# A change to a kernel

A Trainium2 kernel in raw Bass. Each change is traced through the code before it is run; then its result is given, and at the end why.

## The inputs

From the reference program:

~~~python
D_MODEL = 2048
BATCH = 1
SEQ = 1024
DEPTH = 1
CHUNK = 64
EPS = 1e-6
NEG_INF = -1e30
A_HEADS = 6
A_DK = 128
A_DV = 128
A_QF = A_HEADS * A_DK
A_WIDTH = A_HEADS * A_DV
B_HEADS = 5
B_DH = 128
B_WIDTH = B_HEADS * B_DH
B_PREV_CHUNKS = 8
B_BAND = B_PREV_CHUNKS + 1
REL_CLIP = 128
C_HEADS = 5
C_DK = 64
C_DV = 128
C_QK = C_HEADS * C_DK
C_WIDTH = C_HEADS * C_DV
ROPE_BASE = 10000.0
D_MIX = A_WIDTH + B_WIDTH + C_WIDTH
SPLIT_SIZES = (A_QF, A_QF, A_WIDTH, A_WIDTH,
               B_WIDTH, B_WIDTH, B_WIDTH, B_WIDTH,
               C_QK, C_QK, C_WIDTH, C_WIDTH)
D_IN = 2 * A_QF + 2 * A_WIDTH + 4 * B_WIDTH + 2 * C_QK + 2 * C_WIDTH
kernel_name = "hybrid_hgrn2_bandattn_retention"
_drawn_inputs = setup_inputs
def setup_inputs(seed: int = 0) -> dict:
    key = jax.random.key(seed)
    ks = jax.random.split(key, 8)
    x = jax.random.normal(ks[0], (BATCH, SEQ, D_MODEL), jnp.float32)
    w_in = jax.random.normal(ks[1], (DEPTH, D_MODEL, D_IN), jnp.float32) * D_MODEL ** -0.5
    norm_gain = 1.0 + 0.05 * jax.random.normal(ks[2], (DEPTH, D_MODEL), jnp.float32)
    lb_logits = 0.5 * jax.random.normal(ks[3], (DEPTH, A_QF), jnp.float32)
    hgrn_norm_gain = 1.0 + 0.05 * jax.random.normal(ks[4], (DEPTH, A_DV), jnp.float32)
    rel_bias = 0.1 * jax.random.normal(ks[5], (DEPTH, B_HEADS, 2 * REL_CLIP + 1), jnp.float32)
    w_out = jax.random.normal(ks[6], (DEPTH, D_MIX, D_MODEL), jnp.float32) * D_MIX ** -0.5
    final_gain = 1.0 + 0.05 * jax.random.normal(ks[7], (D_MODEL,), jnp.float32)
    return {"x": x, "w_in": w_in, "norm_gain": norm_gain, "lb_logits": lb_logits,
            "hgrn_norm_gain": hgrn_norm_gain, "rel_bias": rel_bias, "w_out": w_out,
            "final_gain": final_gain}
def setup_inputs(seed=0):
    import zlib
    import numpy as np
    out = dict(_drawn_inputs(seed))
    spreads = {}
    factors = {'hgrn_norm_gain': 3.414, 'rel_bias': 29.628}
    for name, (base, spread) in spreads.items():
        noise = np.random.default_rng([zlib.crc32(name.encode()), seed]).standard_normal(out[name].shape)
        drawn = base * np.exp(spread * noise) if base else spread * noise
        out[name] = __import__('jax').numpy.asarray(drawn.astype(out[name].dtype))
    for name, factor in factors.items():
        out[name] = (out[name] * factor).astype(out[name].dtype)
    return out
~~~

## The kernel

This version passes the check below. Parts that the changes do not touch are left out, as marked.

~~~python
from contextlib import ExitStack
import numpy as np
import concourse.bass as bass
from concourse import mybir
F32 = mybir.dt.float32
F32R = mybir.dt.float32r
I8 = mybir.dt.int8
ALU = mybir.AluOpType
ACT = mybir.ActivationFunctionType
AX_X = mybir.AxisListType.X
P = 128
D_MODEL, SEQ = 2048, 1024
KB = D_MODEL // P
GRAN = 4
NG = KB // GRAN
RAW = 2
BLK = SEQ // P
HALF = 512
# ... lines 19 to 21 left out
A_HEADS, A_DK = 6, 128
B_HEADS, B_DH, B_BAND = 5, 128, 5
C_HEADS, C_DK = 5, 64
REL = 2 * 128 + 1
BAND = B_BAND * P
B0, C0 = A_HEADS, A_HEADS + B_HEADS
UNITS = A_HEADS + B_HEADS + C_HEADS
# ... lines 29 to 35 stand in the diff
WIDE = 2
A_M0, A_M1 = 6, 7
A_PARTS = 5
B_M0, B_M1 = 1 + BLK, 2 * BLK
C_M0, C_M1 = 3, 3
M0_B, M1_B = A_HEADS * A_M0, A_HEADS * A_M1
M0_C, M1_C = M0_B + B_HEADS * B_M0, M1_B + B_HEADS * B_M1
PARTS_C = A_HEADS * A_PARTS
M0_O = M0_C + C_HEADS * C_M0
def shape_tables():
# ... lines 46 to 53 left out
    half = C_DK // 2
# ... lines 55 to 59 left out
    for h in range(C_HEADS):
        lg = np.log1p(-np.exp2(-5.0 - h))
        rel = t[None, :] - t[:, None]
        dec[h, :, 0:P] = np.where(rel >= 0, np.exp(lg * np.maximum(rel, 0)), 0.0)
        dec[h, :, P:2 * P] = np.exp(lg * (t + 1.0))[None, :]
        dec[h, :, 2 * P] = np.exp(lg * (P - 1 - t))
# ... lines 66 to 72 stand in the diff
        def sb(name, shape, dt=F32):
# ... lines 74 to 81 stand in the diff
        arena = sb("arena", [P, 16, SEQ])
        rstd = sb("rstd", [P, SEQ])
        ident = sb("ident", [P, P])
        ones = sb("ones", [P, P], F32R)
# ... lines 86 to 89 left out
        fgain_sb = sb("fgain_sb", [P, KB])
# ... lines 91 to 100 left out
        def arr(n):
            return arena[:, n, :]
# ... lines 103 to 108 left out
        T1, T2, T3, GATE, VT, V, Y = range(7)
        Q, K, B, LV0, LV1, SC, ST, KDT, QE = range(7, 16)
        BQ, BK, BP0, BP1, BT0, BT1, BIAS = range(7, 14)
        CQK, CK, CQD, CSC, CST, CKT, CCOS, CSIN, CDEC = range(7, 16)
        LV = [LV0, LV1]
        bias = arena[:, BIAS, 0:BAND]
# ... lines 115 to 122 stand in the diff
        gain_in = sem("gain_in")
        x_in = [sem(f"x_in{n}") for n in range(4)]
        w_in = [sem(f"w_in{n}") for n in range(NG)]
        w_hi_done = sem("w_hi_done")
        w_split = sem("w_split")
        w_used = sem("w_used")
        tile_evicted = sem("tile_evicted")
        half_done = sem("half_done")
        filled = [sem("mix0_filled"), sem("mix1_filled")]
# ... lines 132 to 135 left out
        sq_ready = sem("sq_ready")
        sq_added = sem("sq_added")
        ss_ready = sem("ss_ready")
# ... lines 139 to 179 left out
        y_ready = sem("y_ready")
        y_stored = sem("y_stored")
# ... lines 182 to 191 left out
        c_cos = sem("c_cos")
        c_sin = sem("c_sin")
        c_rot = sem("c_rot")
# ... lines 195 to 207 stand in the diff
        YS = [T3, CCOS, CSIN, VT]
        @block.sync
        def _(sp):
            def load_x(d):
                if d >= 4:
                    sp.wait_ge(h_lo, d - 3)
                    sp.wait_ge(sq_ready, d - 3)
                sp.dma_start(arr(XS[d % 4]), xT[d]).then_inc(x_in[d % 4], 16)
            def load_w(g):
                for q in range(NG):
                    sp.wait_ge(w_split, g * NG + (q + 1 - RAW))
                    sp.dma_start(w_raw[q % RAW][:], w[g, :, q]).then_inc(w_in[q], 16)
# ... lines 220 to 232 left out
            sp.dma_start(ident[:], ident_d).then_inc(const_in, 16)
            sp.dma_start(level_f32, level_d).then_inc(const_in, 16)
            sp.dma_start(start_f32, start_d).then_inc(const_in, 16)
            sp.dma_start(fgain_sb[:], fgain).then_inc(const_in, 16)
            sp.dma_start(hgain_sb[:], hgain).then_inc(const_in, 16)
            sp.dma_start(lb_all[:, 3, :], lbl).then_inc(const_in, 16)
            sp.dma_start(relrow, relb).then_inc(const_in, 16)
            for d in range(4, KB):
# ... lines 241 to 255 stand in the diff
            nc.gpsimd.memset(eps_sb[:], EPS).then_inc(ones_ready, 1)
            pool.wait_ge(ones_ready, 2)
            nc.gpsimd.tensor_tensor(ones[:], ones_f32, ones_f32, ALU.mult).then_inc(ones_ready, 1)
            pool.wait_ge(ones_ready, 3)
            def split_w(g, first=False):
                for q in range(NG):
                    pool.wait_ge(w_in[q], 16 * g + 16)
                    if not first:
                        pool.wait_ge(w_used, g * NG + (q + 1 - NG))
                    nc.gpsimd.tensor_tensor(pool_pad[:], eps_sb[:], eps_sb[:], ALU.mult)
                    nc.gpsimd.tensor_scalar(w_hi[q][:], w_raw[q % RAW][:], 1.0, None,
                                            ALU.mult).then_inc(w_hi_done, 1)
                    pool.wait_ge(w_hi_done, g * NG + q + 1)
# ... lines 269 to 276 stand in the diff
                pass
            def project(g, pair, free, stages):
                pe.wait_ge(tile_evicted, free)
                for q in range(NG):
                    pe.wait_ge(w_split, g * NG + q + 1)
                    for kk in range(GRAN):
                        k = q * GRAN + kk
                        for wt, mv in ((w_hi, mv_hi), (w_hi, mv_lo), (w_lo, mv_hi)):
                            for half in range(2):
                                cols = slice(half * HALF, half * HALF + HALF)
                                last = nc.tensor.matmul(
                                    prj[pair][:, cols], wt[q][:, kk, :], mv[:, k, cols],
                                    start=(k == 0 and wt is w_hi and mv is mv_hi),
                                    stop=(k == KB - 1 and wt is w_lo))
                    last.then_inc(w_used, 1)
                    stages[q]()
            def project_pair(g, pairs, hi, lo, after_granule=(), before_last=nothing):
                steps = [(t, k) for k in range(KB - GRAN) for t in range(2)]
                steps += [(t, k) for t in range(2) for k in range(KB - GRAN, KB)]
                for t, k in steps:
                    s, kk = 2 * (k // GRAN) + t, k % GRAN
                    if (t, k) == (1, KB - GRAN):
                        before_last()
                    if t == 0:
                        pe.wait_ge(hi, k + 1)
                    if kk == 0:
                        pe.wait_ge(w_split, g * NG + s + 1)
                    for wt, mv in ((w_hi, mv_hi), (w_lo, mv_hi), (w_hi, mv_lo)):
                        if t == 0 and mv is mv_lo:
                            pe.wait_ge(lo, k + 1)
                        for half in range(2):
                            cols = slice(half * HALF, half * HALF + HALF)
                            last = nc.tensor.matmul(
                                prj[pairs[t]][:, cols], wt[s % NG][:, kk, :], mv[:, k, cols],
                                start=(k == 0 and wt is w_hi and mv is mv_hi),
                                stop=(k == KB - 1 and mv is mv_lo))
                    if kk == GRAN - 1:
# ... lines 314 to 335 stand in the diff
            def transposes(n, src, wait, value, before):
                pe.wait_ge(const_in, 112)
                pe.wait_ge(wait, value)
                fill(n, before)
                for c in range(BLK):
                    last = nc.tensor.transpose(mixb(n)[:, c, :], blocks(src)[:, c, :], ident[:])
                last.then_inc(filled[n], 1)
# ... lines 343 to 348 left out
            def a_diag(u, half):
                def stage():
                    cols = slice(half * HALF, half * HALF + HALF)
# ... lines 352 to 407 left out
            def sum_squares(n, use, half, before):
                def stage():
                    cols = slice(half * HALF, half * HALF + HALF)
# ... lines 411 to 491 left out
            def c_ss(i, half):
                return sum_squares(0, PARTS_C + 2 * i, half, M0_C + C_M0 * i + 2)
# ... lines 494 to 501 left out
            none8 = [nothing] * 8
            def ones_product(cols):
                return nc.tensor.matmul(mix[0][:, cols], ones[:].bitcast(F32), rstd[:, cols], start=True,
                                        stop=True)
# ... lines 506 to 537 left out
            def c_unit(i, late, pair):
                g = TC + 3 * i
                project(g, pair, g - 1, late[0:4])
                project(g + 1, 1 - pair, g, none8[0:4])
                project(g + 2, pair, g + 1, [c_vtr_k(i), c_scores(i), c_state(i), nothing])
# ... lines 543 to 553 left out
            project(TC, 0, TC - 1, b_late(B_HEADS - 1)[0:4])
            project(TC + 1, 1, TC, b_late(B_HEADS - 1)[4:8])
            project(TC + 2, 0, TC + 1, [nothing, c_vtr_k(0), c_scores(0), c_state(0)])
            with pe.Fori(0, C_HEADS // 2) as j:
# ... lines 558 to 577 stand in the diff
                pass
            def exp(out, src, **kw):
                return nc.scalar.activation(out, src, ACT.Exp, **kw)
            def ln(out, src, **kw):
                return nc.scalar.activation(out, src, ACT.Ln, **kw)
            def inv_rms(src, dst, count, log_done):
                act.wait_ge(ones_ready, 2)
                ln(dst, src, scale=1.0 / count, bias=eps_sb[:, 0:1]).then_inc(*log_done[0:2])
                act.wait_ge(log_done[0], log_done[2])
                return exp(dst, dst, scale=-0.5)
# ... lines 588 to 599 left out
            def store_y(u):
                act.wait_ge(y_ready, u + 1)
                act.dma_start(y_dram[u], arr(Y)).then_inc(y_stored, 16)
# ... lines 603 to 655 left out
            def norm(m, gate, n_o, o_fills, n_ss, ss_fills, first_used, middle=nothing,
                     between=nothing, dst=T1, stored=0):
# ... lines 658 to 703 left out
            def c_unit(i, first_y=nothing, early_y=nothing, middle_y=nothing, late_y=nothing):
                act.wait_ge(y_ready, C0 + i)
                act.dma_start(dec, dec_d[i]).then_inc(cdec_in, 16)
                act.wait_ge(tile_evicted, TC + 3 * i + 1)
                for t1 in (0, C_DK):
                    t2, end = t1 + C_DK // 2, t1 + C_DK
                    nc.scalar.activation(arena[t1:t2, T1, :], arena[t2:end, CQK, :], ACT.Copy,
                                         scale=-1.0).then_inc(c_partner, 1)
                    nc.scalar.activation(arena[t2:end, T1, :], arena[t1:t2, CQK, :],
                                         ACT.Copy).then_inc(c_partner, 1)
                act.wait_ge(c_rot, i + 1)
                act.wait_ge(c_zeroed, 2)
                nc.scalar.activation(arena[0:C_DK, CK, :], arena[C_DK:P, CQK, :], ACT.Copy,
                                     scale=C_DK ** -0.5).then_inc(c_k, 1)
                first_y()
                copy_v(M0_C + C_M0 * i + 1)
                early_y()
# ... lines 721 to 755 stand in the diff
                                     ident[C_DK:P, None, :].to_broadcast([P - C_DK, BLK, P]), ACT.Copy,
                                     scale=0.0).then_inc(c_zeroed, 1)
# ... lines 758 to 781 stand in the diff
                pass
            tt = nc.vector.tensor_tensor
            ts = nc.vector.tensor_scalar
            stt = nc.vector.scalar_tensor_tensor
            def evict(g, pair, dst):
                dve.wait_ge(w_used, NG * g + NG)
                return tt(arr(dst), prj[pair][:], rstd[:], ALU.mult)
            def silu_evict(g, pair, m):
                evict(g, pair, T1).then_inc(tile_evicted, 1)
                dve.wait_ge(tile_evicted, g + 1)
# ... lines 792 to 796 left out
            def states(m, n, rows, st, fills, decay):
                dve.wait_ge(filled[n], fills)
                for c in range(BLK - 1):
                    cur = blocks(st)[0:rows, c + 1, :]
                    inc = mixb(n)[0:rows, c, :]
                    if c == 0:
                        new = nc.vector.tensor_copy(cur, inc)
                    else:
                        dve.wait_ge(state_ready, (BLK - 2) * m + c)
                        new = stt(out=cur, in0=blocks(st)[0:rows, c, :], scalar=decay(c), in1=inc,
# ... lines 807 to 812 left out
            for d in range(KB):
# ... lines 814 to 820 left out
                else:
                    dve.wait_ge(sq_added, d)
                    total = rstd if d == KB - 1 else mix[1]
# ... lines 824 to 979 left out
            def finish_y(u, m, gate, n, o_drain, scale, use, middle=nothing, between=nothing):
                part_low(arr(T2)[:, 0:HALF], use)
                middle()
                part_low(arr(T2)[:, HALF:SEQ], use + 1)
                between()
                scale_y(u, m, gate, n, o_drain, scale, T1)
# ... lines 986 to 1010 left out
            def b_unit(i, first=False):
# ... lines 1012 to 1022 left out
                dve.wait_ge(y_stored, 16 * (B0 + i) + 16)
# ... lines 1024 to 1030 left out
                silu_finish(2 * A_HEADS + i, GATE, 1.0)
                dve.wait_ge(silu_done, 2 * A_HEADS + i + 1)
                dve.wait_ge(drained[1], M1_B + B_M1 * (i + 1))
                tt(arr(Y), arr(Y), arr(GATE), ALU.mult).then_inc(y_ready, 1)
# ... lines 1035 to 1047 stand in the diff
                evict(g, pair, CQK).then_inc(tile_evicted, 1)
                dve.wait_ge(tile_evicted, g + 1)
                tt(arr(T2), arr(CQK), arr(CCOS), ALU.mult).then_inc(c_cos, 1)
                dve.wait_ge(c_partner, 4 * i + 4)
                tt(arr(T3), arr(T1), arr(CSIN), ALU.mult).then_inc(c_sin, 1)
                dve.wait_ge(c_cos, i + 1)
                dve.wait_ge(c_sin, i + 1)
                tt(arr(CQK), arr(T2), arr(T3), ALU.add).then_inc(c_rot, 1)
                dve.wait_ge(c_rot, i + 1)
                dve.wait_ge(cdec_in, 16 * i + 16)
                tt(blocks(CQD), blocks(CQK), dec[:, None, P:2 * P].to_broadcast([P, BLK, P]),
                   ALU.mult).then_inc(c_qd, 1)
                evict(g + 1, 1 - pair, VT).then_inc(tile_evicted, 1)
                dve.wait_ge(filled[1], M1_C + C_M1 * i + 1)
                ts(arena[:, CKT, 0:BLK * C_DK].rearrange("p (c k) -> p c k", c=BLK),
                   mixb(1)[:, :, C_DK:P], dec[:, 2 * P:2 * P + 1], C_DK ** -0.5, ALU.mult,
                   ALU.mult).then_inc(drained[1], 1)
                dve.wait_ge(filled[1], M1_C + C_M1 * i + 2)
# ... lines 1066 to 1137 stand in the diff
    aq, af, ai, ag, bq, bk, bv, bg, cq, ck, cv, cg = [int(n) for n in at[:-1]]
    cols = []
    for h in range(A_HEADS):
        cols += [np.arange(s + P * h, s + P * h + P) for s in (af, aq, ai, ag)]
    for h in range(B_HEADS):
        cols += [np.arange(s + P * h, s + P * h + P) for s in (bq, bk, bv, bg)]
    for h in range(C_HEADS):
        cols += [np.arange(s + C_DK * h, s + C_DK * h + C_DK) for s in (cq, ck)]
        cols += [np.arange(s + P * h, s + P * h + P) for s in (cv, cg)]
# ... lines 1147 to 1157 stand in the diff
            "relb": np.ascontiguousarray(rel_bias[0]),
            "fgain": np.ascontiguousarray(final_gain.reshape(KB, P).T)}
def kernel(**inputs):
# ... lines 1161 to 1167 left out
    out = nc.dram_tensor("outT", (KB, P, SEQ), F32, kind="ExternalOutput").ap()
# ... lines 1169 to 1172 left out
~~~

## The check

Each version is built for the chip and then run in the instruction-level simulator with its race detector on. The run must end, and the outputs must be finite and agree with the reference within bounds. A version can fail by a data race, a semaphore race, a deadlock, NaN or inf, wrong values, a read of memory that it has not written, or a refusal by the build. The simulator fills memory that was never written with NaN and refuses most reads of bytes that still belong to an earlier tile.

## Change 1, to the kernel above

~~~diff
--- before.py
+++ after.py
@@ -29,7 +29,25 @@
 TB = 4 * A_HEADS
 TC = TB + 4 * B_HEADS
 TO = TC + 3 * C_HEADS
-TILES = TO + D_MODEL // P
+W0 = NG * TO
+PAIRS, HK = D_MODEL // P // 2, KB // 2
+A11, A12, A21, A22 = range(4)
+B11, B12, B21, B22 = (0, 0), (0, 1), (1, 0), (1, 1)
+C11, C12, C21, C22 = (0, 0), (0, 1), (1, 0), (1, 1)
+PRODUCTS = [
+    ((A11,), 1, (B12, B22), -1, ((C12, 1), (C22, 1))),
+    ((A22,), 1, (B21, B11), -1, ((C11, 1), (C21, 1))),
+    ((A11, A22), 1, (B11, B22), 1, ((C11, 1), (C22, 1))),
+    ((A21, A22), 1, (B11,), 1, ((C21, 1), (C22, -1))),
+    ((A11, A12), 1, (B22,), 1, ((C12, 1), (C11, -1))),
+    ((A21, A11), -1, (B11, B12), 1, ((C22, 1),)),
+    ((A12, A22), -1, (B21, B22), 1, ((C11, 1),)),
+]
+STEPS = PAIRS * len(PRODUCTS)
+OPEN = 4
+GRANULES = 2 * STEPS
+RAWS = 8
+YSLOTS = 4
 LEVELS = [64, 32, 16, 8, 4, 2, 1]
 NL = len(LEVELS)
 NM = NL - 1
@@ -66,7 +84,7 @@
         dec[h, :, 2 * P + 1] = np.exp(lg * P)
     return {"ident": ident, "level": level, "start": start,
             "rot": np.stack([cos, sin]), "dec": dec}
-def build(nc, xT, w, gain, lbl, hgain, relb, fgain, ident_d, level_d, start_d, rot_d, dec_d, outT):
+def build(nc, xT, w, wo, gain, lbl, hgain, relb, fgain, ident_d, level_d, start_d, rot_d, dec_d, outT):
     y_dram = nc.dram_tensor("y_scratch", (UNITS, P, SEQ), F32, kind="Internal").ap()
     rel_dram = nc.dram_tensor("rel_scratch", (B_HEADS, BAND + P), F32, kind="Internal").ap()
     with ExitStack() as ctx:
@@ -74,8 +92,13 @@
             return ctx.enter_context(nc.sbuf_tensor(name, shape, dt))
         def sem(name):
             return ctx.enter_context(nc.semaphore(name))
+        at = (nc.sbuf_base + 31) // 32 * 32
+        row = 4 * SEQ
         mv_hi = sb("mv_hi", [P, KB, SEQ], F32R)
         mv_lo = sb("mv_lo", [P, KB, SEQ], F32R)
+        raws = nc.alloc_sbuf_tensor_at("raws", [P, RAWS, HALF], F32, offset=at + HK * row)
+        total = nc.alloc_sbuf_tensor_at("total", [P, SEQ], F32, offset=at + (HK + RAWS // 2) * row)
+        y_in = nc.alloc_sbuf_tensor_at("y_in", [P, YSLOTS, SEQ], F32, offset=at + (KB + HK) * row)
         w_raw = [sb(f"w_raw{q}", [P, GRAN, P]) for q in range(RAW)]
         w_hi = [sb(f"w_hi{q}", [P, GRAN, P], F32R) for q in range(NG)]
         w_lo = [sb(f"w_lo{q}", [P, GRAN, P], F32R) for q in range(NG)]
@@ -115,8 +138,21 @@
         BP, BT = [BP0, BP1], [BT0, BT1]
         dec = arena[:, CDEC, 0:2 * P + 2]
         scan_mask = sb("scan_mask", [P, HALF], I8)
+        def half(n):
+            return slice(n * HALF, n * HALF + HALF)
+        def slot(mv, j, i):
+            return mv[:, 4 * (j % 2) + i // 2, half(i % 2)]
+        def raw_buf(m):
+            return raws[:, m % RAWS, :].rearrange("p (k t) -> p k t", k=GRAN)
+        def y_buf(idx, n):
+            return y_in[:, idx % YSLOTS, half(n)]
+        ACC = [7, 8, 12, 15, 9, 10, 11, 5, 2, 4, 13, 14, 0, 1, 3, 6]
+        def acc(p, c):
+            return arena[:, ACC[2 * p + c[0]], half(c[1])]
         prj = [ctx.enter_context(nc.psum_tensor(f"prj{n}", [P, SEQ], F32)) for n in range(2)]
         mix = [ctx.enter_context(nc.psum_tensor(f"mix{n}", [P, SEQ], F32)) for n in range(2)]
+        def bank(s):
+            return prj[1 - (s // 2) % 2][:, half(s % 2)]
         def mixb(n):
             return mix[n][:, :].rearrange("p (c t) -> p c t", c=BLK)
         const_in = sem("const_in")
@@ -195,13 +231,56 @@
         c_k = sem("c_k")
         c_qd = sem("c_qd")
         yl_in = [sem(f"yl_in{n}") for n in range(4)]
-        yl_hi = sem("yl_hi")
-        yl_lo = sem("yl_lo")
-        xr_in = [sem(f"xr_in{n}") for n in range(4)]
+        comb_sum = sem("comb_sum")
+        comb_hi = sem("comb_hi")
+        comb_lo = sem("comb_lo")
+        raw_in = [sem(f"raw_in{n}") for n in range(RAWS)]
+        ys_in = [sem(f"ys_in{n}") for n in range(YSLOTS)]
+        x1_in = [sem(f"x1_in{n}") for n in range(PAIRS)]
+        x2_in = [sem(f"x2_in{n}") for n in range(PAIRS)]
+        wsum_done = sem("wsum_done")
+        wo_hi = sem("wo_hi")
+        acc_done = sem("acc_done")
+        fsq_ready = sem("fsq_ready")
+        fsq_added = sem("fsq_added")
+        fss_ready = sem("fss_ready")
         fin_log = sem("fin_log")
         fin_rstd = sem("fin_rstd")
         out_ready = sem("out_ready")
         out_stored = sem("out_stored")
+        raw_of, raw_granule = {}, []
+        for n in range(2 * OPEN, GRANULES):
+            terms = PRODUCTS[n // 2 // PAIRS][0]
+            raw_of[n] = [len(raw_granule) + t for t in range(len(terms))]
+            raw_granule += [n] * len(terms)
+        def raw_count(m):
+            return 16 * (m // RAWS + 1)
+        def two_terms(n):
+            return len(PRODUCTS[n // 2 // PAIRS][0]) == 2
+        first_sum = min(n for n in range(2 * OPEN, GRANULES) if two_terms(n))
+        def y_terms(idx):
+            return PRODUCTS[idx // HK + 1][2]
+        def y_count(idx):
+            return 16 * sum(len(y_terms(e)) for e in range(idx % YSLOTS, idx + 1, YSLOTS))
+        Y_COMBS = HK * (len(PRODUCTS) - 1)
+        def combs_at(v):
+            if OPEN <= v < PAIRS:
+                return [2 * (v - OPEN), 2 * (v - OPEN) + 1]
+            return [v] if PAIRS <= v < Y_COMBS else []
+        def squares_at(v):
+            j, p = divmod(v, PAIRS)
+            if j == 4:
+                return [(p, C21)]
+            if j == 5:
+                return [(p, C12)] + ([(p - 1, C22)] if p > 0 else [])
+            if j == 6:
+                return [(PAIRS - 1, C22) if p == 0 else (p - 1, C11)]
+            return [(PAIRS - 1, C11)] if v == STEPS else []
+        squares = [(v, p, c) for v in range(STEPS + 1) for p, c in squares_at(v)]
+        last_square = [max(q for q, sq in enumerate(squares) if sq[2][1] == n) for n in range(2)]
+        first_square = [min(q for q, sq in enumerate(squares) if sq[2][1] == n) for n in range(2)]
+        def step_used(s):
+            return W0 + (OPEN + s + 1 if s < OPEN else 2 * s + 2)
         block = ctx.enter_context(nc.Block())
         XS = [T1, T2, T3, GATE]
         SQ = [VT, V]
@@ -241,15 +320,57 @@
                 load_x(d)
                 if d in (5, 6, 10, 12):
                     load_first_w({5: 4, 6: 5, 10: 6, 12: 7}[d])
-            with sp.Fori(2, TILES) as g:
+            with sp.Fori(2, TO) as g:
                 load_w(g)
-            for half in range(2):
-                cols = slice(half * HALF, half * HALF + HALF)
-                for c in range(KB):
-                    sp.wait_ge(out_ready, half * KB + c + 1)
-                    sp.dma_start(outT[c][:, cols], arr(c)[:, cols]).then_inc(out_stored, 16)
+            for n in range(2 * OPEN):
+                sp.wait_ge(w_split, W0 + n + 1 - RAW)
+                sp.dma_start(w_raw[n % RAW][:], wo[n % OPEN, PRODUCTS[0][0][0], n // OPEN]
+                             ).then_inc(w_in[n % NG], 16)
+            def load_raw(n):
+                j, p = divmod(n // 2, PAIRS)
+                for m, ab in zip(raw_of[n], PRODUCTS[j][0]):
+                    if m >= RAWS:
+                        sp.wait_ge(w_split, W0 + raw_granule[m - RAWS] + 1)
+                    sp.dma_start(raw_buf(m), wo[p, ab, n % 2]).then_inc(raw_in[m % RAWS], 16)
+            def load_comb(idx):
+                if idx >= YSLOTS:
+                    sp.wait_ge(comb_lo, HK + idx - YSLOTS + 1)
+                if idx == HK - 1:
+                    sp.wait_ge(y_stored, 16 * (UNITS + 1))
+                for n, (kb, sh) in enumerate(y_terms(idx)):
+                    sp.dma_start(y_buf(idx, n), y_dram[HK * kb + idx % HK][:, half(sh)]
+                                 ).then_inc(ys_in[idx % YSLOTS], 16)
+            def load_residual(p, n, arrived):
+                for row in range(2):
+                    sp.dma_start(acc(p, (row, n)), xT[2 * p + row][:, half(n)]).then_inc(arrived[p], 16)
+            sp.wait_ge(w_used, NG * (TO - 1) + 3)
+            sp.wait_ge(y_stored, 16 * UNITS)
+            for n in range(2 * OPEN, 2 * OPEN + RAWS):
+                load_raw(n)
+            for idx in range(YSLOTS):
+                load_comb(idx)
+            sp.wait_ge(filled[1], M1_C + C_M1 * C_HEADS)
+            for p in range(OPEN):
+                load_residual(p, 1, x2_in)
+            sp.wait_ge(comb_lo, HK)
+            sp.wait_ge(y_stored, 16 * (UNITS + 1))
+            for p in range(OPEN, PAIRS):
+                load_residual(p, 1, x2_in)
+            for p in range(PAIRS):
+                load_residual(p, 0, x1_in)
+            more_combs = {8: (4, 5), 9: (6, 7)}
+            more_combs.update({s: (s - 2,) for s in range(10, Y_COMBS + 2)})
+            for s in range(PAIRS, STEPS):
+                load_raw(2 * s)
+                load_raw(2 * s + 1)
+                for idx in more_combs.get(s, ()):
+                    load_comb(idx)
+            for c in range(2 * KB):
+                n, t = 1 - c // KB, c % KB
+                sp.wait_ge(out_ready, c + 1)
+                sp.dma_start(outT[t][:, half(n)], acc(t // 2, (t % 2, n))).then_inc(out_stored, 16)
             sp.wait_ge(out_stored, 2 * 16 * KB)
-            sp.wait_ge(y_stored, 16 * UNITS)
+            sp.wait_ge(y_stored, 16 * (UNITS + 1))
         @block.gpsimd
         def _(pool):
             nc.gpsimd.memset(ones_f32, 1.0).then_inc(ones_ready, 1)
@@ -269,8 +390,20 @@
                     nc.gpsimd.tensor_tensor(w_lo[q][:], w_raw[q % RAW][:], w_hi[q][:].bitcast(F32),
                                             ALU.subtract).then_inc(w_split, 1)
             split_w(0, first=True)
-            with pool.Fori(1, TILES) as g:
+            with pool.Fori(1, TO) as g:
                 split_w(g)
+            for n in range(2 * OPEN):
+                pool.wait_ge(w_in[n % NG], 16 * (TO + n // NG + 1))
+                pool.wait_ge(w_used, W0 + n + 1 - NG)
+                nc.gpsimd.tensor_scalar(w_hi[n % NG][:], w_raw[n % RAW][:], 1.0, None,
+                                        ALU.mult).then_inc(w_hi_done, 1)
+                pool.wait_ge(w_hi_done, W0 + n + 1)
+                nc.gpsimd.tensor_tensor(w_lo[n % NG][:], w_raw[n % RAW][:], w_hi[n % NG][:].bitcast(F32),
+                                        ALU.subtract).then_inc(w_split, 1)
+            for n in range(2 * OPEN, GRANULES):
+                pool.wait_ge(wo_hi, n + 1 - 2 * OPEN)
+                nc.gpsimd.tensor_tensor(w_lo[n % NG][:], raw_buf(raw_of[n][0]), w_hi[n % NG][:].bitcast(F32),
+                                        ALU.subtract).then_inc(w_split, 1)
         @block.tensor
         def _(pe):
             def nothing():
@@ -314,22 +447,6 @@
                         last.then_inc(w_used, 1)
                     if t == 1 and kk == GRAN - 1 and k // GRAN < len(after_granule):
                         after_granule[k // GRAN]()
-            def project_last(g, pair, free, between):
-                pe.wait_ge(tile_evicted, free)
-                for half in range(2):
-                    cols = slice(half * HALF, half * HALF + HALF)
-                    for k in range(KB):
-                        q, kk = k // GRAN, k % GRAN
-                        if kk == 0 and half == 0:
-                            pe.wait_ge(w_split, g * NG + q + 1)
-                        if half == 1 and k == GRAN:
-                            between()
-                        for wt, mv in ((w_hi, mv_hi), (w_hi, mv_lo), (w_lo, mv_hi)):
-                            last = nc.tensor.matmul(
-                                prj[pair][:, cols], wt[q][:, kk, :], mv[:, k, cols],
-                                start=(k == 0 and wt is w_hi and mv is mv_hi),
-                                stop=(k == KB - 1 and wt is w_lo))
-                    last.then_inc(half_done, 1)
             def fill(n, before):
                 if not (isinstance(before, int) and before == 0):
                     pe.wait_ge(drained[n], before)
@@ -558,20 +675,40 @@
                 c_unit(2 * j + 1, c_late(2 * j), 1)
                 c_unit(2 * j + 2, c_late(2 * j + 1), 0)
             c_out(C_HEADS - 1)()
-            pe.wait_ge(tile_evicted, TO)
-            project_pair(TO, (1, 0), yl_hi, yl_lo, after_granule=[c_ss(C_HEADS - 1, 0), c_ss(C_HEADS - 1, 1)])
-            with pe.Fori(1, KB // 2 - 1) as j:
-                project(TO + 2 * j, 1, TO + 2 * j - 1, none8[0:4])
-                project(TO + 2 * j + 1, 0, TO + 2 * j, none8[0:4])
-            project(TILES - 2, 1, TILES - 3, none8[0:4])
-            def output_ss(half):
-                pe.wait_ge(sq_added, 2 * KB + half)
-                ones_product(slice(half * HALF, half * HALF + HALF)).then_inc(ss_ready, 1)
-            def first_output_ss():
-                fill(0, M0_O)
-                output_ss(0)
-            project_last(TILES - 1, 0, TILES - 2, first_output_ss)
-            output_ss(1)
+            def product(n, s, rows):
+                j = s // PAIRS
+                for i in rows:
+                    pe.wait_ge(comb_lo, HK * j + (i + 1 if j == 0 else HK))
+                    for wt, mv in ((w_hi, mv_hi), (w_hi, mv_lo), (w_lo, mv_hi)):
+                        last = nc.tensor.matmul(
+                            bank(s), wt[n % NG][:, i % GRAN, :], slot(mv, j, i),
+                            start=(i == 0 and wt is w_hi and mv is mv_hi),
+                            stop=(i == HK - 1 and wt is w_lo))
+                return last
+            def granule(n, s, q):
+                pe.wait_ge(w_split, W0 + n + 1)
+                product(n, s, range(GRAN * q, GRAN * q + GRAN)).then_inc(w_used, 1)
+            for p in range(OPEN):
+                pe.wait_ge(tile_evicted, TO - 1 if p < 2 else TO)
+                granule(p, p, 0)
+                if p >= 2:
+                    c_ss(C_HEADS - 1, p - 2)()
+            for p in range(OPEN):
+                pe.wait_ge(w_split, W0 + OPEN + p + 1)
+                product(OPEN + p, p, range(GRAN, HK - 1))
+            for p in range(OPEN):
+                product(OPEN + p, p, [HK - 1]).then_inc(w_used, 1)
+            def output_ss(n):
+                pe.wait_ge(fsq_added, last_square[n] + 1)
+                nc.tensor.matmul(mix[0][:, half(n)], ones[:].bitcast(F32), total[:, half(n)], start=True,
+                                 stop=True).then_inc(fss_ready, 1)
+            for s in range(OPEN, STEPS):
+                pe.wait_ge(acc_done, s - 3)
+                for q in range(2):
+                    granule(2 * s + q, s, q)
+                if s == STEPS - 6:
+                    output_ss(1)
+            output_ss(0)
         @block.scalar
         def _(act):
             def nothing():
@@ -721,35 +858,30 @@
                 sigmoid(2 * A_HEADS + B_HEADS + i)
                 norm(A_HEADS + i, 2 * A_HEADS + B_HEADS + i + 1, 1, M1_C + C_M1 * i + 3, 0,
                      M0_C + C_M0 * i + 3, 2 * A_HEADS + i + 1, middle_y, late_y)
-            def load_y(d):
-                if d >= 4:
-                    act.wait_ge(yl_lo, d - 3)
-                act.dma_start(arr(YS[d % 4]), y_dram[d]).then_inc(yl_in[d % 4], 16)
-            def y_hi(d, src):
-                act.wait_ge(w_used, NG * (TO - 1) + d // GRAN + 1)
-                nc.scalar.activation(mv_hi[:, d, :], src, ACT.Copy).then_inc(yl_hi, 1)
-            def y_hi_loaded(d):
-                act.wait_ge(yl_in[d % 4], 16 * (d // 4 + 1))
-                y_hi(d, arr(YS[d % 4]))
+            def load_y(i):
+                if i >= 4:
+                    act.wait_ge(comb_lo, i - 3)
+                act.dma_start(arr(YS[i % 4])[:, half(0)], y_dram[i][:, half(1)]).then_inc(yl_in[i % 4], 16)
+                if i + HK < UNITS - 1:
+                    act.dma_start(arr(YS[i % 4])[:, half(1)], y_dram[i + HK][:, half(1)]
+                                  ).then_inc(yl_in[i % 4], 16)
+            def first_hi(i):
+                act.wait_ge(comb_sum, i + 1)
+                nc.scalar.activation(slot(mv_hi, 0, i), arr(YS[i % 4])[:, half(0)], ACT.Copy
+                                     ).then_inc(comb_hi, 1)
             def first_y():
                 act.wait_ge(y_stored, 16 * UNITS)
-                for d in range(3):
-                    load_y(d)
+                for i in range(3):
+                    load_y(i)
             def early_y():
                 load_y(3)
-                for d in range(8):
-                    y_hi_loaded(d)
-                    if d % 4 == 3:
-                        for later in range(d + 1, d + 5):
-                            load_y(later)
-            def middle_y():
-                for d in range(8, 12):
-                    y_hi_loaded(d)
-            def late_y():
-                for d in range(12, KB - 1):
-                    load_y(d)
-                for d in range(12, KB - 1):
-                    y_hi_loaded(d)
+                act.wait_ge(w_used, NG * (TO - 1) + 1)
+                for i in range(4):
+                    first_hi(i)
+                for i in range(4, HK):
+                    load_y(i)
+                for i in range(4, HK - 1):
+                    first_hi(i)
             act.wait_ge(y_ready, C0)
             for zeroed in (CK, CST):
                 nc.scalar.activation(arena[C_DK:P, zeroed, :].rearrange("p (c t) -> p c t", c=BLK),
@@ -758,24 +890,47 @@
             with act.Fori(0, C_HEADS - 1) as i:
                 c_unit(i)
                 store_y(C0 + i)
-            c_unit(C_HEADS - 1, first_y, early_y, middle_y, late_y)
-            act.wait_ge(y_ready, UNITS)
-            y_hi(KB - 1, arr(Y))
-            act.wait_ge(yl_lo, KB)
-            for c in range(KB):
-                act.dma_start(arr(c), xT[c]).then_inc(xr_in[c // 4], 16)
-            with act.Fori(0, KB - 1) as c:
-                act.wait_ge(tile_evicted, TO + c + 1)
-                act.wait_ge(sq_added, KB + c)
-                nc.scalar.activation(rstd[:], arr(c), ACT.Square).then_inc(sq_ready, 1)
-            act.wait_ge(sq_added, 2 * KB - 1)
-            for half in range(2):
-                cols = slice(half * HALF, half * HALF + HALF)
-                act.wait_ge(tile_evicted, TILES + half)
-                nc.scalar.activation(rstd[:, cols], arr(KB - 1)[:, cols], ACT.Square).then_inc(sq_ready, 1)
-                act.wait_ge(ss_ready, 2 + half)
-                inv_rms(mix[0][:, cols], rstd[:, cols], D_MODEL,
-                        (fin_log, 1, half + 1)).then_inc(fin_rstd, 1)
+            c_unit(C_HEADS - 1, first_y, early_y)
+            first_hi(HK - 1)
+            store_y(UNITS - 1)
+            def comb_high(idx):
+                act.wait_ge(comb_sum, HK + idx + 1)
+                if len(y_terms(idx)) == 2:
+                    src = mix[0][:, half(idx % 2)]
+                else:
+                    src = y_buf(idx, 0)
+                act.wait_ge(w_used, step_used(PAIRS * (idx // HK) - 1) if idx >= HK else W0 - NG + 2)
+                nc.scalar.activation(slot(mv_hi, idx // HK + 1, idx % HK), src, ACT.Copy).then_inc(comb_hi, 1)
+            def w_high(n):
+                if two_terms(n):
+                    act.wait_ge(wsum_done, n - first_sum + 1)
+                else:
+                    act.wait_ge(raw_in[raw_of[n][0] % RAWS], raw_count(raw_of[n][0]))
+                act.wait_ge(w_used, W0 + n + 1 - NG)
+                nc.scalar.activation(w_hi[n % NG][:], raw_buf(raw_of[n][0]), ACT.Copy).then_inc(wo_hi, 1)
+            def square(q):
+                v, p, c = squares[q]
+                act.wait_ge(acc_done, v)
+                if q >= 2:
+                    act.wait_ge(fsq_added, q - 1)
+                nc.scalar.activation(rstd[:, half(q % 2)], acc(p, c), ACT.Square).then_inc(fsq_ready, 1)
+            def final_rms(n, done):
+                act.wait_ge(fss_ready, done + 1)
+                inv_rms(mix[0][:, half(n)], mix[0][:, half(n)], D_MODEL,
+                        (fin_log, 1, done + 1)).then_inc(fin_rstd, 1)
+            for v in range(STEPS):
+                for idx in combs_at(v):
+                    comb_high(idx)
+                if OPEN <= v + 2 < STEPS:
+                    w_high(2 * v + 4)
+                    w_high(2 * v + 5)
+                for q, sq in enumerate(squares):
+                    if sq[0] == v:
+                        square(q)
+                if v == STEPS - 5:
+                    final_rms(1, 0)
+            square(len(squares) - 1)
+            final_rms(0, 1)
         @block.vector
         def _(dve):
             def nothing():
@@ -1035,13 +1190,17 @@
             b_unit(0, first=True)
             with dve.Fori(1, B_HEADS) as i:
                 b_unit(i)
-            def y_lo(d, src):
-                dve.wait_ge(yl_hi, d + 1)
-                tt(mv_lo[:, d, :], src, mv_hi[:, d, :].bitcast(F32), ALU.subtract).then_inc(yl_lo, 1)
-            def y_lo_loaded(first, end):
-                for d in range(first, end):
-                    dve.wait_ge(yl_in[d % 4], 16 * (d // 4 + 1))
-                    y_lo(d, arr(YS[d % 4]))
+            def first_sums(first, end):
+                for i in range(first, end):
+                    cur = arr(YS[i % 4])
+                    dve.wait_ge(yl_in[i % 4], 32 * (i // 4) + (32 if i < HK - 1 else 16))
+                    other = cur[:, half(1)] if i < HK - 1 else arr(Y)[:, half(1)]
+                    tt(cur[:, half(0)], cur[:, half(0)], other, ALU.subtract).then_inc(comb_sum, 1)
+            def first_los(first, end):
+                for i in range(first, end):
+                    dve.wait_ge(comb_hi, i + 1)
+                    tt(slot(mv_lo, 0, i), arr(YS[i % 4])[:, half(0)], slot(mv_hi, 0, i).bitcast(F32),
+                       ALU.subtract).then_inc(comb_lo, 1)
             def c_unit(i, pair, last=False):
                 g = TC + 3 * i
                 heads = A_HEADS + i
@@ -1066,72 +1225,96 @@
                 tt(blocks(CSC), mixb(1), dec[:, None, 0:P].to_broadcast([P, BLK, P]),
                    ALU.mult).then_inc(drained[1], 1)
                 if last:
-                    y_lo_loaded(0, 4)
+                    first_sums(0, 4)
+                    first_los(0, 4)
                 states(heads, 0, C_DK, CST, M0_C + C_M0 * i + 2,
                        lambda c: dec[0:C_DK, 2 * P + 1:2 * P + 2])
                 m = 2 * A_HEADS + B_HEADS + i
                 if last:
-                    y_lo_loaded(4, 8)
+                    first_sums(4, HK - 1)
+                    first_los(4, HK - 1)
                 silu_evict(g + 2, pair, m)
                 silu_finish(m, GATE, 1.0)
-                finish_y(C0 + i, heads, m + 1, 1, M1_C + C_M1 * i + 3, 1.0, PARTS_C + 2 * i,
-                         (lambda: y_lo_loaded(8, 12)) if last else nothing,
-                         (lambda: y_lo_loaded(12, KB - 1)) if last else nothing)
+                finish_y(C0 + i, heads, m + 1, 1, M1_C + C_M1 * i + 3, 1.0, PARTS_C + 2 * i)
             dve.wait_ge(ctab_in, 32)
             with dve.Fori(0, C_HEADS // 2) as j:
                 c_unit(2 * j, 0)
                 c_unit(2 * j + 1, 1)
             c_unit(C_HEADS - 1, 0, last=True)
             dve.wait_ge(y_ready, UNITS)
-            y_lo(KB - 1, arr(Y))
-            def residual(c, pair, cols=slice(0, SEQ)):
-                return tt(arr(c)[:, cols], prj[pair][:, cols], arr(c)[:, cols],
-                          ALU.add).then_inc(tile_evicted, 1)
-            def add_squares(c):
-                dve.wait_ge(sq_ready, KB + c + 1)
-                dve.wait_ge(sq_added, KB + c)
-                tt(mix[1][:], mix[1][:], rstd[:], ALU.add).then_inc(sq_added, 1)
-            def scale_half(half, first, end):
-                cols = slice(half * HALF, half * HALF + HALF)
-                dve.wait_ge(fin_rstd, half + 1)
-                for c in range(first, end):
-                    stt(out=arr(c)[:, cols], in0=arr(c)[:, cols], scalar=fgain_sb[:, c:c + 1],
-                        in1=rstd[:, cols], op0=ALU.mult, op1=ALU.mult).then_inc(out_ready, 1)
-            dve.wait_ge(w_used, NG * (TO + 2) - 1)
-            dve.wait_ge(xr_in[0], 16 * 4)
-            residual(0, 1)
-            dve.wait_ge(w_used, NG * (TO + 2))
-            residual(1, 0)
-            dve.wait_ge(sq_ready, KB + 1)
-            nc.vector.tensor_copy(mix[1][:], rstd[:]).then_inc(sq_added, 1)
-            add_squares(1)
-            for group in range(1, 4):
-                dve.wait_ge(xr_in[group], 16 * 4)
-            with dve.Fori(1, KB // 2 - 1) as j:
-                for c, pair in ((2 * j, 1), (2 * j + 1, 0)):
-                    dve.wait_ge(w_used, NG * (TO + c) + NG)
-                    residual(c, pair)
-                    add_squares(c)
-            dve.wait_ge(w_used, NG * (TILES - 1))
-            residual(KB - 2, 1)
-            add_squares(KB - 2)
-            def last_residual(half):
-                cols = slice(half * HALF, half * HALF + HALF)
-                dve.wait_ge(half_done, half + 1)
-                residual(KB - 1, 0, cols)
-            def last_squares(half):
-                cols = slice(half * HALF, half * HALF + HALF)
-                dve.wait_ge(sq_ready, 2 * KB + half)
-                dve.wait_ge(sq_added, 2 * KB - 1)
-                tt(rstd[:, cols], mix[1][:, cols], rstd[:, cols], ALU.add).then_inc(sq_added, 1)
-            last_residual(0)
-            last_squares(0)
-            scale_half(0, 0, 9)
-            last_residual(1)
-            scale_half(0, 9, 10)
-            last_squares(1)
-            scale_half(0, 10, KB)
-            scale_half(1, 0, KB)
+            first_sums(HK - 1, HK)
+            first_los(HK - 1, HK)
+            def weight_sum(n):
+                a, b = raw_of[n]
+                for m in (a, b):
+                    dve.wait_ge(raw_in[m % RAWS], raw_count(m))
+                sign = PRODUCTS[n // 2 // PAIRS][1]
+                tt(raw_buf(a), raw_buf(a), raw_buf(b), ALU.add if sign > 0 else ALU.subtract
+                   ).then_inc(wsum_done, 1)
+            def comb_add(idx):
+                dve.wait_ge(ys_in[idx % YSLOTS], y_count(idx))
+                if idx >= 2:
+                    dve.wait_ge(comb_lo, HK + idx - 1)
+                if len(y_terms(idx)) == 2:
+                    sign = PRODUCTS[idx // HK + 1][3]
+                    tt(mix[0][:, half(idx % 2)], y_buf(idx, 0), y_buf(idx, 1),
+                       ALU.add if sign > 0 else ALU.subtract).then_inc(comb_sum, 1)
+                else:
+                    nc.vector.memset(wait_pad[:], 0.0).then_inc(comb_sum, 1)
+            def comb_low(idx):
+                dve.wait_ge(comb_hi, HK + idx + 1)
+                src = mix[0][:, half(idx % 2)] if len(y_terms(idx)) == 2 else y_buf(idx, 0)
+                hi, lo = slot(mv_hi, idx // HK + 1, idx % HK), slot(mv_lo, idx // HK + 1, idx % HK)
+                tt(lo, src, hi.bitcast(F32), ALU.subtract).then_inc(comb_lo, 1)
+            def accumulate(s):
+                j, p = divmod(s, PAIRS)
+                dve.wait_ge(w_used, step_used(s))
+                if j < 2:
+                    arrived = (x2_in, x1_in)[j]
+                    dve.wait_ge(arrived[p], 32)
+                else:
+                    dve.wait_ge(acc_done, s - PAIRS + 1)
+                updates = PRODUCTS[j][4]
+                for c, sign in updates:
+                    last = tt(acc(p, c), acc(p, c), bank(s), ALU.add if sign > 0 else ALU.subtract)
+                last.then_inc(acc_done, 1)
+            def add_square(q):
+                v, p, c = squares[q]
+                dve.wait_ge(fsq_ready, q + 1)
+                if q > 0:
+                    dve.wait_ge(fsq_added, q)
+                cols = half(c[1])
+                out = total if q in last_square else mix[1]
+                if q in first_square:
+                    new = nc.vector.tensor_copy(out[:, cols], rstd[:, half(q % 2)])
+                else:
+                    new = tt(out[:, cols], mix[1][:, cols], rstd[:, half(q % 2)], ALU.add)
+                new.then_inc(fsq_added, 1)
+            def add_squares_of(v):
+                for q, sq in enumerate(squares):
+                    if sq[0] == v:
+                        add_square(q)
+            def scale_half(n, first, end):
+                dve.wait_ge(fin_rstd, 2 - n)
+                for t in range(first, end):
+                    out = acc(t // 2, (t % 2, n))
+                    stt(out=out, in0=out, scalar=fgain_sb[:, t:t + 1], in1=mix[0][:, half(n)],
+                        op0=ALU.mult, op1=ALU.mult).then_inc(out_ready, 1)
+            for v in range(STEPS):
+                if PAIRS <= v + 3 < STEPS and two_terms(2 * v + 6):
+                    weight_sum(2 * v + 6)
+                    weight_sum(2 * v + 7)
+                for idx in combs_at(v):
+                    comb_add(idx)
+                add_squares_of(v - 1)
+                for idx in combs_at(v):
+                    comb_low(idx)
+                if v >= STEPS - 4:
+                    scale_half(1, 4 * (v - STEPS + 4), 4 * (v - STEPS + 4) + 4)
+                accumulate(v)
+            add_squares_of(STEPS - 1)
+            add_squares_of(STEPS)
+            scale_half(0, 0, KB)
 def layouts(x, w_in, norm_gain, lb_logits, hgrn_norm_gain, rel_bias, w_out, final_gain):
     sizes = [A_HEADS * A_DK] * 4 + [B_HEADS * B_DH] * 4 + [C_HEADS * C_DK] * 2 + [C_HEADS * P] * 2
     at = np.concatenate([[0], np.cumsum(sizes)])
@@ -1147,11 +1330,13 @@
     cols = np.concatenate(cols)
     def tiles(m):
         return m.reshape(NG, GRAN, P, -1, P).transpose(3, 2, 0, 1, 4)
-    w = np.concatenate([tiles(w_in[0][:, cols]), tiles(w_out[0])])
-    for g in (0, TO):
-        both = w[g:g + 2].transpose(2, 0, 1, 3, 4).reshape(2, NG, P, GRAN, P)
-        w[g:g + 2] = both.transpose(0, 2, 1, 3, 4)
+    w = tiles(w_in[0][:, cols])
+    both = w[0:2].transpose(2, 0, 1, 3, 4).reshape(2, NG, P, GRAN, P)
+    w[0:2] = both.transpose(0, 2, 1, 3, 4)
+    wo = w_out[0].reshape(2, 2, GRAN, P, PAIRS, 2, P).transpose(4, 5, 0, 1, 3, 2, 6)
+    wo = np.ascontiguousarray(wo).reshape(PAIRS, 4, 2, P, GRAN, P)
     return {"xT": np.ascontiguousarray(x[0].T).reshape(KB, P, SEQ), "w": np.ascontiguousarray(w),
+            "wo": wo,
             "gain": np.ascontiguousarray(norm_gain[0].reshape(KB, P).T),
             "lbl": np.ascontiguousarray(lb_logits[0].reshape(A_HEADS, P).T),
             "hgain": np.ascontiguousarray(hgrn_norm_gain[0].reshape(P, 1)),
~~~

### Trace

1. The hunks in order.
   - Constants: tile loops now end at `TO`, `PRODUCTS` holds seven block products, and `STEPS` is 56.
   - `build` arguments: `wo` is added.
   - SBUF: `raws`, `total` and `y_in` are placed over `mv_hi` and `mv_lo`.
   - Helpers: `half`, `slot`, `acc`, `bank`.
   - Semaphores and schedules: `comb_*`, `raw_in`, `ys_in`, `x1_in`, `x2_in`, `wo_hi`, `acc_done`, `fsq_*`, `squares_at`.
   - SP: loads of `wo`, y and residuals, then output stores.
   - Pool: the `w_lo` split per granule.
   - PE: `product`, `granule`, `output_ss`.
   - ACT: `first_hi`, `comb_high`, `w_high`, `square`, `final_rms`.
   - DVE: sums, `accumulate`, `add_square`, `scale_half`.
   - `layouts`: `wo` is built.

2. Is the algebra right? `wo` becomes (pair, output row, kb, q, P, GRAN, P), so `ab = 2*row + kb`, matching A11, A12, A21, A22. The products are A11(B12-B22), A22(B21-B11), (A11+A22)(B11+B22), (A21+A22)B11, (A11+A12)B22, (A21-A11)(B11+B12) and (A12-A22)(B21+B22). Their signs into C are Strassen's. The first product loads half 1 of rows i and i+8 and subtracts. This closes.

3. Do the overlays collide? `slot` uses tiles 0..7 of each mv tensor. `raws` is 8*2048 = 16384 bytes, tiles 8..11 of `mv_hi`. `total` is tile 12 of `mv_hi`, and `y_in` is tiles 8..11 of `mv_lo`. SP waits for `NG * (TO - 1) + 3`, three granules covering k = 0..11. The ranges are disjoint and free, given that `mv_hi` starts at `at`.

4. Opening counts. `yl_in[3]` gets 32 for i=3 and 16 for i=7, since 7+8 is not below 15; the wait is 32+16 = 48. `load_y(4)` waits for `comb_lo` 1, which needs `first_hi(0)`, issued earlier. `y_stored` reaches 16*UNITS before the last store is issued, and ACT has waited for it, so that store cannot fill the earlier count.

5. PE opening. Steps 0 and 1 use both banks of `prj[1]` after `TO - 1`; steps 2 and 3 use `prj[0]` after `TO`. `w_used` runs W0+1..4, then W0+5..8, which is `step_used`. Step 4 ends at W0+10. Later steps wait for `acc_done` s-3, so the same bank's step s-4 is drained. Each accumulation group owns its bank.

6. Can the weight ring deadlock? For two-term products a step takes four of eight raws. At v=15 DVE sums step 18, whose raws need step 16 split. ACT issues `w_high(32)` and `w_high(33)` at v=14, needing sums from v=13 and PE step 14. PE step 14 needs `acc_done` 11. DVE has passed all of these. At v=14, step 17 needs step 15 split, whose high parts are issued at ACT v=13. No cycle results.

7. Combinations. idx 0..7 run at v=4..7, and idx=v from 8 to 47. `comb_add(idx)` waits until `comb_low(idx-2)` has completed, so its `mix[0]` bank is free. The slot being overwritten belongs to product idx//8-1, whose last step is 8*(idx//8)-1, exactly the `w_used` wait. A single-term combination waits for `ys_in` before its `memset` signals, so ACT and DVE may read `y_buf`. These orders close.

8. Residuals. `x2_in` covers half 1 for product 0 and `x1_in` covers half 0 for product 1. Tiles used by p<4 are free after the last `filled[1]`; the others wait for eight `comb_lo` and the final y store. Those orders close on the visible uses.

9. Squares. There are 8 for C21, 15 at j=5, one C22 at v=48, seven C11 and the final one, 32 in all. `last_square` is q=31 for half 0 and q=23 for half 1. PE waits for `fsq_added` 24 after step 50, and DVE supplies that at v=49. Counts and buffer reuse close.

10. Which object does `total` name at each use? `build` binds `total` to the new SBUF tensor. PE's `output_ss` reads `total[:, half(n)]`, and no PE assignment of that name is printed, so it reads mv_hi tile 12. In the DVE function, however, the unchanged loop directly under `for d in range(KB):` contains `total = rstd if d == KB - 1 else mix[1]`. That assignment makes `total` a local of the DVE `_`. `add_square` is nested in the same `_` and does not assign `total`, so its `out = total if q in last_square else mix[1]` resolves to that local. After d=15 the local is `rstd`.

11. Follow q=23. DVE reads `mix[1]` half 1 and `rstd[:, half(1)]`, and writes the result to `rstd[:, half(1)]`. It then increments `fsq_added` to 24. ACT's q=24 square writes half 0, and q=25 waits for `fsq_added` 24, so no race follows. q=31 writes `rstd` half 0 after q=30's value was consumed and signalled. The counts proceed normally, but the tensor read by PE never receives either sum.

12. What does PE read? Tile 12 of `mv_hi` holds the rounded, gained input x from the projections. `slot` never reaches tile 12, and neither `raws` nor `y_in` covers it. The bytes were written and the write is ordered before PE, so an address-based memory check has valid data there. `ones_product`'s replacement sums 128 signed x values per sequence column rather than nonnegative squares.

13. ACT's `final_rms(1, 0)` computes Ln of that sum divided by 2048 plus `EPS`. With x normally drawn, about half of the 512 columns have a negative sum, typically near -11, giving about -0.005. `EPS` of 1e-6 does not repair it. The logarithm of a negative argument is NaN; Exp preserves it, and `scale_half` would multiply it into the outputs.

14. Remaining operands. `scale_half` has one PSUM tensor input, `accumulate` has one, and `comb_low` has at most one. The ACT write into `mix[0]` is F32. GpSimd touches only SBUF, as the Trainium skill on PSUM requires. `wait_pad` is defined in no printed line, so it is left undecided. `half` in PE, ACT and DVE resolves to the helper as far as the printed lines show.

15. The certain fault is the captured name `total`: DVE writes the final square sums to `rstd`, while PE reads old signed x from mv_hi. It occurs on every schedule without disturbing semaphore counts. The first visible failure should be NaN from Ln in the final normalization; finite wrong values are the lesser alternative.

Verdict before the run: it produces NaN or inf (chance of passing: 4 in 100).

### Result

The version read memory that it had not written, or went out of bounds.

~~~text
RuntimeError: Attempt to read data for sbuf tensor total_50 (id: 9) accessed memory that's potentially conflicting with
  - mv_hi (line 92, 
~~~

## Trying a fix

Step 10 found it. `total_50` (id: 9) is the overlay that PE's `output_ss` reads though DVE never wrote it; its bytes still belong to `mv_hi`, where the message is cut after line 92. Renaming the overlay at all three uses frees it from DVE's local `total`.

~~~diff
--- before.py
+++ after.py
@@ -98,5 +98,5 @@
         mv_lo = sb("mv_lo", [P, KB, SEQ], F32R)
         raws = nc.alloc_sbuf_tensor_at("raws", [P, RAWS, HALF], F32, offset=at + HK * row)
-        total = nc.alloc_sbuf_tensor_at("total", [P, SEQ], F32, offset=at + (HK + RAWS // 2) * row)
+        sq_total = nc.alloc_sbuf_tensor_at("sq_total", [P, SEQ], F32, offset=at + (HK + RAWS // 2) * row)
         y_in = nc.alloc_sbuf_tensor_at("y_in", [P, YSLOTS, SEQ], F32, offset=at + (KB + HK) * row)
         w_raw = [sb(f"w_raw{q}", [P, GRAN, P]) for q in range(RAW)]
@@ -701,5 +701,5 @@
             def output_ss(n):
                 pe.wait_ge(fsq_added, last_square[n] + 1)
-                nc.tensor.matmul(mix[0][:, half(n)], ones[:].bitcast(F32), total[:, half(n)], start=True,
+                nc.tensor.matmul(mix[0][:, half(n)], ones[:].bitcast(F32), sq_total[:, half(n)], start=True,
                                  stop=True).then_inc(fss_ready, 1)
             for s in range(OPEN, STEPS):
@@ -1285,5 +1285,5 @@
                     dve.wait_ge(fsq_added, q)
                 cols = half(c[1])
-                out = total if q in last_square else mix[1]
+                out = sq_total if q in last_square else mix[1]
                 if q in first_square:
                     new = nc.vector.tensor_copy(out[:, cols], rstd[:, half(q % 2)])
~~~

DVE now writes half 1 of `sq_total` at q=23 and half 0 at q=31. PE waits for `fsq_added` 24 and 32 before reading those halves, so each read follows its write. Tile 12 of `mv_hi` is idle by then. No count or space total changes. The remaining risk is a fault hidden behind the stopped read, in the final scaling, the output stores or the product sums; the printed counts for these close. Chance of passing: 83 in 100.

The patched version passed the check.

The pass confirms that the sums now land in the tensor that PE reads, and that no second fault stood behind the stopped read. It cures the fault: `add_square` and `output_ss` name one tensor, on the simulator (the patched version was not run on a chip). No wait, overlap or part of the change is given up. Renaming DVE's local instead would also do, but its uses may lie in left-out lines.

## Why change 1 failed

The deciding rule comes from the check's description and the message: the simulator refuses most reads through one tensor of bytes that still belong to another, and it refused this matmul's read. Python's scoping supplies the rest, since an assignment anywhere in a function, with no `nonlocal` or `global` for the name, makes the name local to it, and a nested function that does not assign the name reads that local. Before the change the same DVE line was harmless, because no printed outer `total` existed.

By the code a chip would be harmed too: PE would sum old projection inputs, and the normalization would be wrong (not run). What the chip's Ln returns for a negative argument is not settled here.

The trace in hindsight. The forecast before the first run missed: it named NaN, but the run stopped earlier, at the read. Steps 10 and 11 hold and decide the case.

Step 12 is false at "an address-based memory check has valid data there": the read through `total` was refused. Step 15 is false at "The first visible failure should be NaN from Ln": the refused read comes before any Ln of the final normalization.

The recounts hold: 32 squares, the last ones q=23 and q=31, tile 8+4=12, about -11/2048=-0.005. Step 8 rested partly on left-out lines, and step 14 left `wait_pad` and other definitions open. The patched version keeps those lines and passes, so these doubts are settled for the simulator.

To carry over. When a change adds a tensor in an outer function and nested engine functions use it, search each of them for an older assignment to the same name. When the tensor overlays another's bytes, confirm that a write through the new name precedes its first read.
